# A change to a kernel

A Trainium2 kernel in Tile. Each change is traced through the code before it is run; then its result is given, and at the end why.

## The inputs

From the reference program:

~~~python
D_MODEL = 1024
BATCH = 1
SEQ = 512
DEPTH = 2
DEC_BATCH = 8
DEC_SEQ = 8
PAST_LEN = 2048
PAGE_SIZE = 128
RET_HEADS = 8
RET_DK = 64
RET_DV = 128
RET_CHUNK = 128
SWA_HEADS = 8
SWA_KV_HEADS = 2
SWA_GROUP = SWA_HEADS // SWA_KV_HEADS
SWA_HD = 64
WINDOW = 128
MEM_HEADS = 4
MEM_HD = 128
N_MEM = 256
D_FF = 4 * D_MODEL
ROPE_THETA = 10000.0
LN_EPS = 1e-5
GN_EPS = 1e-5
ALPHA = (2 * DEPTH) ** 0.25
BETA = (8 * DEPTH) ** -0.25
RET_QK_W = RET_HEADS * RET_DK
RET_V_W = RET_HEADS * RET_DV
SWA_Q_W = SWA_HEADS * SWA_HD
SWA_KV_W = SWA_KV_HEADS * SWA_HD
MEM_W = MEM_HEADS * MEM_HD
IN_WIDTHS = (RET_QK_W, RET_QK_W, RET_V_W, RET_V_W, SWA_Q_W, SWA_KV_W, SWA_KV_W, MEM_W, D_MODEL, D_MODEL, D_MODEL)
IN_IS_VALUE = (False, False, True, False, False, False, True, False, False, False, False)
IN_W = sum(IN_WIDTHS)
IN_OFFSETS = [int(o) for o in np.cumsum(IN_WIDTHS)[:-1]]
kernel_name = 'hybrid_retention_sinkswa_memxattn_step'
F32 = jnp.float32
~~~

The reference program's inputs, by name, type and shape:

~~~text
x_prompt: float32 [1, 512, 1024]
x_sample: float32 [8, 8, 1024]
state_ret: float32 [2, 8, 8, 64, 128]
cache_swa_k: float32 [2, 8, 128, 2, 64]
cache_swa_v: float32 [2, 8, 128, 2, 64]
cache_mem_k: float32 [2, 8, 256, 4, 128]
cache_mem_v: float32 [2, 8, 256, 4, 128]
mem_prompt: float32 [1, 256, 1024]
w_in: float32 [2, 1024, 7424]
w_br_ret: float32 [2, 1024, 1024]
w_br_swa: float32 [2, 512, 1024]
w_br_mem: float32 [2, 512, 1024]
w_out: float32 [2, 1024, 1024]
w_mem_kv: float32 [2, 1024, 1024]
attn_sinks: float32 [2, 8]
ret_gn_g: float32 [2, 8, 128]
ln1_g: float32 [2, 1024]
ln1_b: float32 [2, 1024]
w_up: float32 [2, 1024, 4096]
w_down: float32 [2, 4096, 1024]
ln2_g: float32 [2, 1024]
ln2_b: float32 [2, 1024]
~~~

## The kernel

This version passes the check below. Parts that the changes do not touch are left out, as marked.

~~~python
import numpy as np
import concourse.bass as bass
import concourse.bacc as bacc
import concourse.tile as tile
from concourse import mybir
from concourse.bass_utils import run_bass_kernel_spmd
F32 = mybir.dt.float32
F32R = mybir.dt.float32r
I32 = mybir.dt.int32
AF = mybir.ActivationFunctionType
ALU = mybir.AluOpType
AX = mybir.AxisListType
PSUM = bass.MemoryType.PSUM
DRAM = bass.MemoryType.DRAM
P = 128
D = 1024
SEQ = 512
DEPTH = 2
NB = 8
NT = 8
PAST = 2048
EPS = 1e-5
ALPHA = (2 * DEPTH) ** 0.25
NG = {"A": 256, "B": 320}
OFF = {"A": 0, "B": 256}
TOK = SEQ + NB * NT
UNITS = 154
SKEW_WO = 8
SKEW_UP = 8
LOOK = 24.0
EARLY = 0.6
EARLY_PE = -0.9
LEAD = 4.0
DN_SKEW = 7
START = 3
UPB = 2
STEP = 2
FAST = ((0, "A"), (0, "B"), (16, "A"), (16, "B"))
FAST_S = FAST
WARM = 8
XFROM = 5
XFLEX = True
XLANE = 2
N_A = 25
N_B = 15
SHUF = [(i + 16) % 32 for i in range(32)]
NEG = -1.0e30
COLS = dict(zip(
    ("rq", "rk", "rv", "rg", "sq", "sk", "sv", "mq", "gr", "gs", "gm"),
    (0, 512, 1024, 2048, 3072, 3584, 3712, 3840, 4352, 5376, 6400)))
def head_perm():
    n = np.arange(64)
    q, r = n // 32, n % 32
    return np.where(r < 16, q * 16 + r, 32 + q * 16 + (r - 16))
def gammas():
    return 1.0 - np.exp2(-5.0 - np.arange(8, dtype=np.float64))
def unit_order():
    o = [("mk", m) for m in range(4)] + [("mv", i) for i in range(4)]
    for p in range(4):
        o += [("rk", p), ("rq", p), ("rv", p, 0), ("rv", p, 1), ("rg", 2 * p), ("rg", 2 * p + 1)]
    o += [("sv", 0), ("sk", 0)] + [("sq", m) for m in range(4)]
    for m in range(8):
        o += [("gr", m), ("br", m)]
    o += [("mq", m) for m in range(4)]
    for g, b in (("gs", "bs"), ("gm", "bm")):
        for i in range(4):
# ... lines 67 to 71 left out
def pack_weights(w_in, w_br_ret, w_br_swa, w_br_mem, w_out, w_mem_kv, w_up, w_down):
# ... lines 73 to 77 left out
    def full(w, cols):
        return w[:, cols].reshape(8, P, P).transpose(1, 0, 2)
    def half(w, i):
        a = w[:, i * 256:(i + 1) * 256].reshape(4, P, 2, P)
        return a.transpose(1, 2, 0, 3).reshape(P, 8, P)
    for l in range(DEPTH):
        wb_swa = w_br_swa[l][swa_rows]
        for u, key in enumerate(order):
            k, m = key[0], key[1]
            if k in ("rq", "rk"):
# ... lines 88 to 92 left out
            elif k == "sk":
                v = full(w_in[l], COLS[k] + np.concatenate([perm, 64 + perm]))
            elif k in ("sv", "rg", "mq", "gr", "gs", "gm"):
                v = full(w_in[l], COLS[k] + m * P + np.arange(P))
            elif k == "rv":
# ... lines 98 to 100 left out
                v = a.transpose(1, 0, 2).reshape(P, 8, P)
            elif k == "mk":
                v = full(w_mem_kv[l], m * P + np.arange(P))
            elif k == "mv":
                a = w_mem_kv[l][m * 256:(m + 1) * 256, 512:].reshape(2, P, 512)
                v = a.transpose(1, 0, 2).reshape(P, 8, P)
# ... lines 107 to 120 left out
def make_consts():
# ... lines 122 to 125 left out
    pos = np.concatenate([np.arange(SEQ), np.tile(PAST + np.arange(NT), NB)]).astype(np.float32)
# ... lines 127 to 134 left out
    rope = np.stack([np.tile(cosT, (2, 1)), np.tile(sinT, (2, 1))], 1).astype(np.float32)
# ... lines 136 to 174 left out
    c["mm"] = np.tile(mm.reshape(1, 128).astype(np.float64), (P, 1))
    off, parts, o = {}, [], 0
# ... lines 177 to 181 left out
def mm_us(n):
    return n / 2400.0 + 0.0025
# ... lines 184 to 210 left out
def dn_skew(l):
    return 8 if l == DEPTH - 1 else DN_SKEW
class Clock:
    HOP = 0.15
    def __init__(self):
        self.te = dict.fromkeys(("tensor", "vector", "scalar", "gpsimd", "sync", "dma"), 0.0)
        self.mem = {}
    @property
    def now(self):
        return self.te["tensor"]
    @staticmethod
    def span(ap):
        step, rows = ap.ap[0]
        lo, p0 = ap.offset % step, ap.offset // step
        return lo, lo + sum((n - 1) * abs(st) for st, n in ap.ap[1:]) + 1, p0, p0 + rows
    def last(self, ap, kinds, eng=None):
        lo, hi, p0, p1 = self.span(ap)
        t = 0.0
        for l, h, q0, q1, kind, end, e in self.mem.get(ap.tensor.name, ()):
            if kind in kinds and l < hi and lo < h and q0 < p1 and p0 < q1:
                t = max(t, end if e == eng and (kind == "r" or eng == "tensor") else end + self.HOP)
        return t
    def note(self, ap, kind, end, eng):
        lo, hi, p0, p1 = self.span(ap)
        m = self.mem.setdefault(ap.tensor.name, [])
        if kind == "w":
            m[:] = [x for x in m if not (lo <= x[0] and x[1] <= hi and p0 <= x[2] and x[3] <= p1)]
        else:
            m[:] = [x for x in m if x[4] == "w" or x[6] != eng or x[:4] != (lo, hi, p0, p1)]
        m.append((lo, hi, p0, p1, kind, end, eng))
    def ready(self, aps):
        return max(self.last(a, "w") for a in aps)
    def free(self, name):
        return max((x[5] for x in self.mem.get(name, ())), default=0.0) + self.HOP
# ... lines 245 to 281 left out
    def __init__(self, eng, name, clock):
        self.eng, self.name, self.clock = eng, name, clock
    def __getattr__(self, fn):
        f = getattr(self.eng, fn)
        if fn == "preload_act_table_set":
            return f
        def timed(*a, **kw):
            r = f(*a, **kw)
            aps = [x for x in list(a) + [v for k, v in kw.items() if k != "accum_out"] if hasattr(x, "free_size")]
            local = [x for x in aps if x.space != DRAM]
            if local:
                self.clock.op(self.name, fn, local[0], local[1:], kw, aps[0].space == DRAM)
            return r
        return timed
class Engines:
    def __init__(self, nc, clock):
        for k in ("tensor", "vector", "scalar", "gpsimd", "sync"):
            setattr(self, k, Timed(getattr(nc, k), k, clock))
# ... lines 300 to 302 left out
    def __init__(self, clock):
        self.t = 0.0
        self.clock = clock
        self.gens = []
        self.tick = None
        self.late = []
    def add(self, gen, lane=0):
        self.gens.append([gen, self.clock.now, lane])
        self.gens.sort(key=lambda r: r[2])
    def later(self, fn, wait, *aps):
        self.late.append((self.t + wait, fn, aps))
    def flush(self, upto=None):
        due = [x for x in self.late if upto is None or x[0] <= upto or self.ok(x[2])]
        self.late = [x for x in self.late if x not in due]
        for _, f, _ in due:
            f()
    def ok(self, cond):
        if isinstance(cond, float):
            return cond <= self.clock.now
        return self.clock.ready(cond) - (EARLY_PE if isinstance(cond, Pe) else EARLY) <= self.clock.now
# ... lines 323 to 338 left out
    def step(self, rec):
        try:
            v = next(rec[0])
            rec[1] = self.clock.now + v if isinstance(v, float) else v
        except StopIteration:
            self.gens.remove(rec)
    def finish(self, gen):
        for rec in list(self.gens):
            while rec[0] is gen and rec in self.gens:
                self.step(rec)
    def drain(self):
        self.flush()
        while self.gens:
            busy = set()
            for rec in list(self.gens):
                if rec[2] in busy:
                    continue
                busy.add(rec[2])
                self.step(rec)
class Builder:
    def __init__(self, nc, tc, I, O, coff, pools):
        self.tc, self.I, self.O, self.coff = tc, I, O, coff
        self.clock = Clock()
        self.nc = Engines(nc, self.clock)
        self.sb, self.ps, self.dr = pools
        self.n = 0
        self.fill = Filler(self.clock)
# ... lines 366 to 373 left out
        self.fill.tick = self.tick
    def tile(self, shape, dt=F32, tag="A", bufs=None):
        self.n += 1
        bufs = bufs or {"A": N_A, "B": N_B}[tag]
        return self.sb.tile(shape, dt, tag=tag, name=f"{tag}{self.n}", bufs=bufs)
    def dram(self, shape):
        self.n += 1
        return self.dr.tile(shape, F32, tag=f"d{self.n}", name=f"d{self.n}", bufs=1)
    def bank(self, tag):
        self.n += 1
        t = self.ps.tile([P, 512], F32, tag=tag, name=f"p{tag}{self.n}", bufs={"g": 3, "a": 5}[tag])
        if tag == "g":
            self.banks.append(t.tensor.name)
            if len(self.banks) > 3:
                te = self.clock.te
                te["tensor"] = max(te["tensor"], self.clock.free(self.banks[-4]))
        return t
    def u(self, n=320):
        return self.tile([P, 320], tag="u", bufs=5)[:, :n]
    def tt(self):
        return self.tile([P, 320], tag="t", bufs=4)
    def small(self, n, tag):
        return self.tile([P, n], tag=tag, bufs=2)
    def warm(self):
        self.qz = self.tile([P, 2, 320], tag="qz", bufs=1)
        for e in range(2):
            self.nc.vector.memset(self.qz[:, e], 0.0)
        ps = self.bank("a")
        for _ in range(WARM):
            self.nc.tensor.matmul(ps[:, 0:128], lhsT=self.qz[:, 0, 0:128], rhs=self.qz[:, 0, 0:128], start=True,
                                  stop=True)
        t = self.small(2, "rr")
        self.nc.scalar.activation(t, self.qz[:, 0, 0:2], AF.Exp)
    def consts(self):
        self.ones = self.tile([P, P], F32R, tag="ones", bufs=1)
        t = self.u(P)
        self.nc.vector.memset(t, 1.0 / D)
        self.nc.scalar.copy(self.ones, t)
        w = self.I["cst"].shape[1]
        self.cst = self.tile([P, w], tag="cst", bufs=1)
        self.rope = self.tile([P, 2, TOK], tag="rope", bufs=1)
        self.par = self.tile([P, DEPTH, 52], tag="par", bufs=1)
    def c(self, name, rows=P):
        a, b = self.coff[name]
        return self.cst[:rows, a:b]
    def soonest(self, choices, *ins):
        c = self.clock
        t = max([c.now] + [c.ready((i,)) for i in ins])
        return getattr(self.nc, min(choices, key=lambda x: max(c.te[x[0]], t) + x[1])[0])
    def pick(self, *ins, bias=0.0):
        n = ins[0].free_size()
        return self.soonest((("vector", 0.068 + n / 960.0 + bias), ("gpsimd", 0.15 + n / 480.0)), *ins)
    def rounded(self, hi, src):
        n = src.free_size()
        e = self.soonest((("scalar", 0.094 + n / 1200.0), ("vector", 0.2 + n / 1920.0)), src)
        (e.copy if e is self.nc.scalar else e.tensor_copy)(hi, src)
    def split_into(self, hi, lo, src, flexible=False):
        if flexible:
            self.rounded(hi, src)
        else:
            self.nc.scalar.copy(hi, src)
        e = self.pick(hi) if flexible else self.nc.vector
        e.tensor_tensor(lo, src, hi.bitcast(F32), ALU.subtract)
    def fetch(self, u):
        self.raw[u] = self.tile([P, 8, P], tag="A")
        self.nc.sync.dma_start(self.raw[u], self.I["wall"][u])
        if u >= XFROM:
            next(self.between, lambda: None)()
    def split(self, u):
# ... lines 443 to 451 left out
        hi = self.tile([P, 8, P], F32R)
        lo = self.tile([P, 8, P], F32R, tag=tl)
        self.split_into(hi, lo, raw, True)
        self.w[u] = (hi, lo)
    def tick(self):
        n, u = len(self.use), self.split_next
        if u >= n or u - self.done > self.cap or self.use[u] > self.fill.t + LOOK:
            return
        c = self.clock
        urgent = self.use[u] < self.fill.t + LEAD
        if urgent or c.te["scalar"] < c.now + 0.3 and (u not in self.raw or c.ready((self.raw[u],)) < c.now):
            self.feed()
    def feed(self):
        while self.dma_next <= min(self.split_next + 2, len(self.use) - 1):
            self.fetch(self.dma_next)
            self.dma_next += 1
        self.split(self.split_next)
        self.split_next += 1
    def run(self, steps, cap=3):
        self.cap = cap
        last = {}
        for i, (units, *_) in enumerate(steps):
            for u in units:
                last[u] = i
        for i, (units, fn, tick) in enumerate(steps):
            while units and self.split_next <= max(units):
                self.feed()
            fn()
            for u in units:
                if last[u] == i:
                    self.done = max(self.done, u)
                    self.w.pop(u, None)
            if tick:
                self.fill.advance(tick)
    def gemm(self, ps, u, slots, xs):
        hi, lo = self.w[u]
        mm = self.nc.tensor.matmul
        n = len(slots)
        cols = ps.shape[1]
        for i, s in enumerate(slots):
            xh, xl = xs(i)
            mm(ps, lhsT=hi[:, s, :], rhs=xh, start=(i == 0), stop=False)
            mm(ps, lhsT=lo[:, s, :], rhs=xh, start=False, stop=False)
            mm(ps, lhsT=hi[:, s, :], rhs=xl, start=False, stop=(i == n - 1))
            if i % 2 and i < n - 1:
                self.fill.advance(6 * mm_us(cols))
    def mstep(self, u, g, X, evac, slots=range(8), base=0):
        n = NG[g]
        def fn():
            ps = self.bank("g")[:, :n]
            self.gemm(ps, u, list(slots), lambda i: (X[g]["h"][i // 4][:, i % 4, :], X[g]["l"][i // 4][:, i % 4, :]))
            evac(g, ps)
        return ([u], fn, 6 * mm_us(n))
    def both(self, u, X, evac, slots=range(8)):
        return [self.mstep(u, g, X, evac, slots) for g in "AB"]
    def pair_tiles(self, dt=F32):
        return {"A": self.tile([P, 4, 256], dt, tag="A"), "B": self.tile([P, 4, 320], dt, tag="B")}
    def feat_tiles(self, nt):
        r = {}
        for g in "AB":
            r[g] = {"h": [], "l": []}
            for k in "hl":
                for j in range(nt):
                    r[g][k].append(self.tile([P, 4, NG[g]], F32R, tag=g))
        return r
    def load_x(self, X):
        sync = self.nc.sync
        raws = []
        def part(g, j):
            raw = self.tile([P, 4, NG[g]], tag=g)
            sync.dma_start(raw, self.I["xT"][:, 4 * j:4 * j + 4, OFF[g]:OFF[g] + NG[g]])
            raws.append((g, raw))
        def const(*names):
            for k in names:
                sync.dma_start(getattr(self, k), self.I[k])
        todo = [lambda: part("A", 0), lambda: part("A", 1), lambda: const("cst"), lambda: part("B", 0),
                lambda: part("B", 1), lambda: const("rope", "par")]
        def split():
            for i in range(4):
                while i >= len(raws):
                    yield 0.5
                g, raw = raws[i]
                yield (raw,)
                X.setdefault(g, {"h": [], "l": []})
                h = self.tile([P, 4, NG[g]], F32R, tag=g)
                lo = self.tile([P, 4, NG[g]], F32R, tag=g)
                self.split_into(h, lo, raw, XFLEX)
                X[g]["h"].append(h)
                X[g]["l"].append(lo)
        self.between = iter(todo)
        return split()
    def load_mem(self, M):
        M["h"] = [self.tile([P, 4, 256], F32R) for _ in range(2)]
        M["l"] = [self.tile([P, 4, 256], F32R) for _ in range(2)]
        raws = [self.tile([P, 4, 256]) for _ in range(2)]
        for j in range(2):
            self.nc.scalar.dma_start(raws[j], self.I["memT"][:, 4 * j:4 * j + 4, :])
        for j in range(2):
            yield (raws[j],)
            self.split_into(M["h"][j], M["l"][j], raws[j])
    def start(self):
        M = self.M = {}
        mem = [self.tile([P, 4, 256]) for _ in range(2)]
        M["h"] = [self.tile([P, 4, 256], F32R) for _ in range(2)]
        M["l"] = [self.tile([P, 4, 256], F32R) for _ in range(2)]
        raw = [self.tile([P, 8, P]) for _ in range(START)]
        for u in range(START):
            self.w[u] = (self.tile([P, 8, P], F32R), self.tile([P, 8, P], F32R))
        parts = []
# ... lines 561 to 567 left out
        for h, o, r, src in parts:
            self.nc.sync.dma_start(r, src)
        for h, o, r, src in parts:
# ... lines 571 to 575 left out
    def first(self, evac):
        M = self.M
# ... lines 578 to 591 left out
    def rsqrt(self, out, v, n):
        V = self.nc.vector
        i = self.tile([P, n], I32, tag="gn", bufs=2)
        a = self.tile([P, n], F32, tag="gn", bufs=2)
        V.tensor_scalar(i, v.bitcast(I32), 1, None, ALU.logical_shift_right)
        V.tensor_scalar(out.bitcast(I32), i, -1.0, float(0x5F3759DF), ALU.mult, ALU.add)
        for _ in range(3):
            V.tensor_tensor(a, out, out, ALU.mult)
            V.scalar_tensor_tensor(a, a, -0.5, v, ALU.mult, ALU.mult)
            V.scalar_tensor_tensor(out, a, 1.5, out, ALU.add, ALU.mult)
    def norm_ev(self, g, y, l, gi, eps, out, scale=None, bias=1.0):
        nc = self.nc
        V, S, T, G = nc.vector, nc.scalar, nc.tensor, nc.gpsimd
# ... lines 605 to 607 left out
        def gb(q):
            return self.par[:, l, gi + q:gi + q + 1], self.par[:, l, gi + 8 + q:gi + 9 + q]
        def mean(ps, src, fast=True):
            if not fast or out is None and g == "A":
                yield Pe((src,))
                T.matmul(ps, lhsT=self.ones.bitcast(F32), rhs=src, start=True, stop=True)
                return
            yield (src,)
            hi, lo = (self.tt()[:, :n].bitcast(F32R) for _ in range(2))
            self.split_into(hi, lo, src, True)
            yield Pe((lo,))
            for i, x in enumerate((hi, lo)):
                T.matmul(ps, lhsT=self.ones, rhs=x, start=(i == 0), stop=(i == 1))
        def shift():
            pm = self.bank("a")[:, :n]
            yield from mean(pm, st["acc"], (gi, g) in FAST_S)
            yield (pm,)
            st["c"] = self.u(n)
            V.tensor_scalar(st["c"], pm, 4.0, None, ALU.mult)
            cb = st["c"].unsqueeze(1).to_broadcast([P, 4, n])
            self.pick(y[1], st["c"], bias=bias).tensor_tensor(y[1], y[1], cb, ALU.subtract)
        def half():
            c = st.pop("c")
            V.tensor_tensor(y[0], y[0], c.unsqueeze(1).to_broadcast([P, 4, n]), ALU.subtract)
            sq = self.tile([P, 4, n], tag=g)
            S.activation(sq, y[0], AF.Square)
            yield (sq,)
            V.scalar_tensor_tensor(st["acc"], c, -4.0, st["acc"], ALU.mult, ALU.add)
            self.pick(sq[:, 0:2], sq[:, 2:4], bias=bias).tensor_tensor(sq[:, 0:2], sq[:, 0:2], sq[:, 2:4], ALU.add)
            self.pick(sq[:, 0], sq[:, 1], bias=bias).tensor_tensor(sq[:, 0], sq[:, 0], sq[:, 1], ALU.add)
            self.pick(st["s2"], sq[:, 0], bias=bias).tensor_tensor(st["s2"], st["s2"], sq[:, 0], ALU.add)
        def last():
# ... lines 640 to 643 left out
            t = self.tile([P, 320], tag="ln", bufs=2)[:, :n]
# ... lines 645 to 652 left out
            r0 = self.tile([P, 320], tag="ln", bufs=2)[:, :n]
# ... lines 654 to 660 left out
            a = self.tile([P, 320], tag="ln", bufs=2)[:, :n]
# ... lines 662 to 666 left out
            def mult(i):
                j, k = pieces[i]
                if i == 2 and out is not None:
                    V.tensor_tensor(y[1], y[1], mb, ALU.subtract)
                e = G if i == 3 and out is None else V
                e.tensor_tensor(y[j][:, k], y[j][:, k], rb, ALU.mult)
                return y[j][:, k]
            def affine(q, dst, src, eng):
                gam, bet = gb(q)
                if eng is S:
                    S.activation(dst, src, AF.Identity, scale=gam, bias=bet)
                else:
                    V.tensor_scalar(dst, src, gam, bet, ALU.mult, ALU.add)
            def end(i):
                j, k = pieces[i]
                for q in (k.start, k.start + 1):
                    affine(4 * j + q, y[j][:, q], y[j][:, q], V)
                h = out[g]["h"][j][:, k]
                self.pick(y[j][:, k], h).tensor_tensor(out[g]["l"][j][:, k], y[j][:, k], h.bitcast(F32), ALU.subtract)
            if out is not None:
                out[g]["h"] += [self.tile([P, 4, n], F32R, tag=g) for _ in range(2)]
                out[g]["l"] += [self.tile([P, 4, n], F32R, tag=g) for _ in range(2)]
# ... lines 689 to 713 left out
        def ev(m, ps):
# ... lines 715 to 721 left out
            if m == 0:
                st["acc"] = self.tile([P, n], tag="acc" + g, bufs=1)
# ... lines 724 to 731 left out
            if m == 4:
                st["s2"] = self.tile([P, 512], tag={"A": "s", "B": "rc"}[g], bufs=1)[:, :n]
# ... lines 734 to 751 left out
    def rope_evac(self, ps, out, o, n):
        V = self.nc.vector
        sh = self.u(n)
        V.stream_shuffle(sh, ps, SHUF)
        V.tensor_tensor(out, ps, self.rope[:, 0, o:o + n], ALU.mult)
        V.tensor_tensor(sh, sh, self.rope[:, 1, o:o + n], ALU.mult)
        V.tensor_tensor(out, out, sh, ALU.add)
    def retention(self, l, p, qk, rv, sg, GR):
        nc = self.nc
        V, S, T = nc.vector, nc.scalar, nc.tensor
# ... lines 762 to 764 left out
        rc = self.tile([P, 512], tag="rc", bufs=1)
        nc.gpsimd.dma_start(rc, self.I["rc"][p])
        s0 = self.tile([P, 2, 512])
# ... lines 768 to 771 left out
        v2 = self.tile([P, 2, 256], F32R)
        self.split_into(v2[:64, 0], v2[:64, 1], rv[:64, 4, :])
        S.copy(v2[64:], v2[:64])
        vz = [self.tile([P, 2, 4, P], F32R) for _ in range(2)]
# ... lines 776 to 780 left out
        Pt = self.tile([P, 2, 4, P])
# ... lines 782 to 804 left out
        kq = self.tile([P, 2, 512])
# ... lines 806 to 809 left out
        ks = self.tile([64, 512])
# ... lines 811 to 814 left out
        kz = self.tile([P, 256], F32R)
# ... lines 816 to 836 left out
        s = self.tile([P, 4, P], tag="s", bufs=1)
# ... lines 838 to 854 left out
        ps = [self.bank("a"), self.bank("a")]
# ... lines 856 to 886 left out
        gn = self.tile([P, 2, 4, P])
        gs = self.tile([P, P], tag="u", bufs=5)
# ... lines 889 to 899 left out
        wt = self.tile([P, 2, 512])
        ws = self.tile([P, 2, 64], tag="ws", bufs=1)
# ... lines 902 to 904 left out
        ps = [self.bank("a"), self.bank("a")]
# ... lines 906 to 915 left out
        for src, g_, a, b in ((wt[:, :, 0:256], "A", 0, 256), (wt[:, :, 256:512], "B", 0, 256), (ws, "B", 256, 320)):
# ... lines 917 to 920 left out
    def softmax_swa(self, sb, ng, w, sink, mtag):
        nc = self.nc
        V, S = nc.vector, nc.scalar
# ... lines 924 to 948 left out
    def hi_lo(self, hi, lo, src):
        self.nc.scalar.copy(hi, src)
        yield (hi,)
        e = self.nc.vector if src.space == PSUM else self.pick(src, hi)
        e.tensor_tensor(lo, src, hi.bitcast(F32), ALU.subtract)
    def swa_prompt(self, l, c, sq, sk, sv, SW):
        nc = self.nc
        V, S, T = nc.vector, nc.scalar, nc.tensor
# ... lines 957 to 962 left out
        sb = [self.tile([P, 4, w]) for _ in range(2)]
        if c:
            qs = self.tile([P, 2, 4, P], F32R)
            kt = self.tile([P, 2, 2, 256], F32R)
# ... lines 967 to 971 left out
            for kv in range(2):
                r, o = slice(kv * 64, kv * 64 + 64), slice(64 - kv * 64, 128 - kv * 64)
                V.tensor_tensor(kt[r, kv, 1], sk[r, ks], kt[r, kv, 0].bitcast(F32), ALU.subtract)
                V.tensor_tensor(qs[o, kv], sq[g][r, :, a:a + P], qs[r, kv].bitcast(F32), ALU.subtract)
            yield (kt[64:, 1, 1],)
            for kv in range(2):
                r, o = slice(kv * 64, kv * 64 + 64), slice(64 - kv * 64, 128 - kv * 64)
                S.copy(kt[o, kv], kt[r, kv])
        for kv in range(2):
            r = slice(kv * 64, kv * 64 + 64)
            if c:
                yield Pe((qs[:, kv], kt[:, kv]))
            pss = [self.bank("a"), self.bank("a")]
            for h in range(4):
                o = pss[h // 2][:, h % 2 * w:(h % 2 + 1) * w]
                if c:
                    for j in range(2):
                        T.matmul(o, lhsT=qs[:, kv, h, :], rhs=kt[:, kv, j, :], start=(j == 0), stop=(j == 1))
                else:
                    T.matmul(o, lhsT=sq[g][r, h, a:a + P], rhs=sk[r, ks], start=True, stop=True)
            for ip in range(2):
                yield (pss[ip],)
                V.scalar_tensor_tensor(sb[kv][:, 2 * ip:2 * ip + 2, :],
                                       pss[ip][:, :2 * w].rearrange("p (i k) -> p i k", i=2),
                                       0.125, mask.unsqueeze(1).to_broadcast([P, 2, w]), ALU.mult, ALU.add)
        if c:
            del qs, kt
        del pss
        yield from self.softmax_swa(sb, 4, w, self.par[:, l, 40:48], "sw")
        pT = {}
        for kb in range(kb0, 2):
            pT[kb] = self.tile([P, 2, 512])
            pss = [self.bank("a"), self.bank("a")]
            for kv in range(2):
                o = (kb - kb0) * P
                for i in range(4):
                    T.transpose(pss[kv][:, i * P:(i + 1) * P], sb[kv][:, i, o:o + P], ident)
            yield (pss[0],)
            V.tensor_copy(pT[kb][:, 0, :], pss[0])
            yield (pss[1],)
            S.copy(pT[kb][:, 1, :], pss[1])
        del sb, pss
        yield Pe((pT[1],))
        ps = self.bank("a")
        for kb in range(kb0, 2):
            for kv in range(2):
                T.matmul(ps[kv * 64:kv * 64 + 64, :], lhsT=sv[:, c - 1 + kb, kv * 64:kv * 64 + 64],
                         rhs=pT[kb][:, kv, :], start=(kb == kb0), stop=(kb == 1))
        yield (ps,)
        yield from self.hi_lo(SW[g]["h"][0][:, :, a:a + P], SW[g]["l"][0][:, :, a:a + P],
                              ps.rearrange("p (i q) -> p i q", i=4))
    def swa_sample(self, l, sq, sk, sv, SW):
        nc = self.nc
        V, S, T = nc.vector, nc.scalar, nc.tensor
        ident = self.c("ident")
        kc = self.tile([P, 8, P])
        nc.gpsimd.dma_start(kc, self.I["swk"][l])
        vc = self.tile([P, 8, P])
        nc.gpsimd.dma_start(vc, self.I["swv"][l])
        sb = self.tile([P, 4, 160])
        qs = self.tile([P, 8, 32], tag="u", bufs=5)
        V.tensor_copy(qs.rearrange("p b (g t) -> p b g t", g=4),
                      sq["B"][:, :, 256:320].rearrange("p g (b t) -> p b g t", b=8))
        yield Pe((kc, qs))
        pss = [self.bank("a"), self.bank("a")]
        for kv in range(2):
            r = slice(kv * 64, kv * 64 + 64)
            for f in range(2):
                for b4 in range(4):
                    b = f * 4 + b4
                    qa = qs[r, b, :]
                    for rhs, o, n in ((kc[r, b, :], 0, P), (sk[r, 512 + f * 32:544 + f * 32], P, 32)):
                        T.matmul(pss[kv][b4 * 32:b4 * 32 + 32, f * 160 + o:f * 160 + o + n], lhsT=qa, rhs=rhs,
                                 start=True, stop=True, tile_position=(kv * 64, b4 * 32))
        for kv in range(2):
            yield (pss[kv],)
            V.scalar_tensor_tensor(sb[:, 2 * kv:2 * kv + 2, :], pss[kv][:, :320].rearrange("p (f k) -> p f k", f=2),
                                   0.125, self.c("sm").unsqueeze(1).to_broadcast([P, 2, 160]), ALU.mult, ALU.add)
        del pss
        yield from self.softmax_swa([sb], 4, 160, self.par[:, l, 48:52], "ss")
        pc = self.tile([P, 4, P])
        pn = self.tile([64, 2, P])
        ps = self.bank("a")
# ... lines 1055 to 1058 left out
        yield (ps, p2)
        S.copy(pc, ps.rearrange("p (j q) -> p j q", j=4))
        for kv in range(2):
            for f in range(2):
                V.tensor_copy(pn[f * 32:f * 32 + 32, kv, :], p2[:32, (2 * kv + f) * P:(2 * kv + f + 1) * P])
        del ps, p2
        yield Pe((pc, pn, vc))
        for f in range(2):
            po = self.bank("a")
            fr = slice(f * 32, f * 32 + 32)
            for kv in range(2):
                d = slice(kv * 64, kv * 64 + 64)
                T.matmul(po[d, 0:P], lhsT=sv[fr, 4, d], rhs=pn[fr, kv, :], start=True, stop=False,
                         tile_position=(f * 32, kv * 64))
                for b4 in range(4):
                    o = b4 * 32
                    T.matmul(po[d, o:o + 32], lhsT=vc[:, f * 4 + b4, d], rhs=pc[:, 2 * kv + f, o:o + 32],
                             start=False, stop=(b4 == 3))
            yield (po,)
            o = po[:, 0:P].rearrange("p (b g t) -> p g b t", b=4, g=4)
            cs = slice(256 + f * 32, 288 + f * 32)
            hi = SW["B"]["h"][0][:, :, cs].rearrange("p g (b t) -> p g b t", b=4)
            lo = SW["B"]["l"][0][:, :, cs].rearrange("p g (b t) -> p g b t", b=4)
            yield from self.hi_lo(hi, lo, o)
    def mem_prompt(self, h, mq, mk, mv, ME):
        nc = self.nc
        V, S, T = nc.vector, nc.scalar, nc.tensor
        ident = self.c("ident")
        sc = 128.0 ** -0.5
        p = self.tile([P, 4, 256])
        m = self.small(4, "mm")
        den = self.small(4, "md")
        yield Pe((mk,))
        pss = [self.bank("a"), self.bank("a")]
        for c in range(4):
            T.matmul(pss[c // 2][:, c % 2 * 256:(c % 2 + 1) * 256], lhsT=mq["AB"[c // 2]][:, h, c % 2 * P:(c % 2 + 1) * P],
                     rhs=mk[:, h, :], start=True, stop=True)
        for cp in range(2):
            yield (pss[cp],)
            V.tensor_reduce(m[:, 2 * cp:2 * cp + 2], pss[cp].rearrange("p (i k) -> p i k", i=2), AX.X, ALU.max)
        V.tensor_scalar(m, m, -sc, None, ALU.mult)
        yield (m,)
        for c in range(4):
            S.activation(p[:, c], pss[c // 2][:, c % 2 * 256:(c % 2 + 1) * 256], AF.Exp, bias=m[:, c:c + 1], scale=sc,
                         accum_out=den[:, c:c + 1])
            if c % 2:
                yield (den[:, c:c + 1],)
        del pss
        V.reciprocal(den, den)
        for c in range(4):
            V.tensor_scalar(p[:, c], p[:, c], den[:, c:c + 1], None, ALU.mult)
        yield Pe((p,))
        pT = self.tile([P, 2, 512])
        pss = [self.bank("a"), self.bank("a")]
        for kb in range(2):
            for c in range(4):
                T.transpose(pss[kb][:, c * P:(c + 1) * P], p[:, c, kb * P:(kb + 1) * P], ident)
        yield (pss[0],)
        V.tensor_copy(pT[:, 0, :], pss[0])
        yield (pss[1],)
        S.copy(pT[:, 1, :], pss[1])
        del pss, p
        yield Pe((pT, mv))
        ps = self.bank("a")
        for kb in range(2):
            T.matmul(ps, lhsT=mv[:, kb, h * P:(h + 1) * P], rhs=pT[:, kb, :], start=(kb == 0), stop=(kb == 1))
        yield (ps,)
        for i, g in enumerate("AB"):
            yield from self.hi_lo(ME[g]["h"][0][:, h, 0:256], ME[g]["l"][0][:, h, 0:256], ps[:, i * 256:(i + 1) * 256])
    def mem_load(self, name, l, b):
        t = self.tile([P, 4, 256] if name == "mck" else [P, 2, 512])
        self.nc.gpsimd.dma_start(t, self.I[name][l, b])
        return t
    def mem_ahead(self, kt, l, f):
        kt += [self.mem_load("mck", l, f * 4 + b) for b in range(2)]
        yield 0.0
    def mem_sample(self, kt, l, f, mq, ME):
        nc = self.nc
        V, S, T = nc.vector, nc.scalar, nc.tensor
        ident = self.c("ident")
        sc = 128.0 ** -0.5
        mm = self.c("mm").rearrange("p (b c) -> p b c", b=4)
        qz = self.tile([P, 4, 4, 32], tag="B")
        for b in range(4):
            V.tensor_tensor(qz[:, b], mq["B"][:, :, 256 + f * 32:288 + f * 32],
                            mm[:, b].unsqueeze(1).to_broadcast([P, 4, 32]), ALU.mult)
        ps = self.bank("a")
        for b in range(4):
            yield Pe((kt[b], qz))
            for h in range(4):
                T.matmul(ps[h * 32:h * 32 + 32, 0:256], lhsT=qz[:, b, h, :], rhs=kt[b][:, h, :],
                         start=(b == 0), stop=(b == 3), tile_position=(0, h * 32))
            if b < 2:
# ... lines 1152 to 1155 left out
        p = self.tile([P, 256], tag="u", bufs=5)
# ... lines 1157 to 1160 left out
        S.activation(p, ps[:, 0:256], AF.Exp, bias=m, scale=sc, accum_out=den)
        yield Pe((p,))
        V.reciprocal(den, den)
        ps = self.bank("a")
        for kb in range(2):
            T.transpose(ps[:, kb * P:(kb + 1) * P], p[:, kb * P:(kb + 1) * P], ident)
        pz = self.tile([P, 2, 4, P], tag="B")
        for kb in range(2):
            yield (ps[:, kb * P:(kb + 1) * P],)
            for b in range(4):
                V.tensor_tensor(pz[:, kb, b].rearrange("p (h c) -> p h c", h=4),
                                ps[:, kb * P:(kb + 1) * P].rearrange("p (h c) -> p h c", h=4),
                                mm[:, b].unsqueeze(1).to_broadcast([P, 4, 32]), ALU.mult)
        po = self.bank("a")
        for b in range(4):
            yield Pe((vt[b], pz))
            for kb in range(2):
                for h in range(4):
                    T.matmul(po[h * 32:h * 32 + 32, 0:P], lhsT=pz[:, kb, b, h * 32:h * 32 + 32],
                             rhs=vt[b][:, kb, h * P:(h + 1) * P], start=(b == 0 and kb == 0),
                             stop=(b == 3 and kb == 1), tile_position=(0, h * 32))
            if b < 2:
                vt.append(self.mem_load("mcv", l, f * 4 + b + 2))
        o = self.tile([P, P], tag="u", bufs=5)
        yield (po,)
        V.tensor_scalar(o, po[:, 0:P], den, None, ALU.mult)
        yield Pe((o,))
        ps = self.bank("a")
        T.transpose(ps[:, 0:P], o, ident)
# ... lines 1190 to 1193 left out
    def layer(self, l, X, pre):
        nc = self.nc
        V, S, T = nc.vector, nc.scalar, nc.tensor
        ident = self.c("ident")
        uid = {k: l * UNITS + i for i, k in enumerate(unit_order())}
        M = self.M
        mk = self.tile([P, 4, 256])
        mv = self.tile([P, 2, 512])
        mkd = self.dram([P, 4, 256])
        mvd = self.dram([P, 2, 512])
        if l == 0:
            self.xs = self.dram([P, 8, TOK])
        steps = []
        def mk_ev(m, ps):
            S.copy(mk[:, m, :], ps)
        def mk_step(m):
            def fn():
                ps = self.bank("g")[:, :256]
                self.gemm(ps, uid["mk", m], list(range(8)),
                          lambda i: (M["h"][i // 4][:, i % 4, :], M["l"][i // 4][:, i % 4, :]))
                mk_ev(m, ps)
            return ([uid["mk", m]], fn, 6 * mm_us(256))
        if l == 0:
            steps.append(self.first(mk_ev))
        steps += [mk_step(m) for m in range(0 if l else START, 4)]
        mvps = {}
        def mv_step(i):
            def fn():
                if i == 0:
                    mvps[0], mvps[1] = self.bank("g"), self.bank("g")
                hi, lo = self.w[uid["mv", i]]
                hi = hi.rearrange("p (k a) c -> p k (a c)", k=2)
                lo = lo.rearrange("p (k a) c -> p k (a c)", k=2)
# ... lines 1227 to 1236 left out
                if i == 3:
                    for t in range(2):
                        S.copy(mv[:, t, :], mvps[t])
                    nc.gpsimd.dma_start(self.O["mv"][l], mv)
                    nc.gpsimd.dma_start(mvd, mv)
                    nc.gpsimd.dma_start(mkd, mk)
            return ([uid["mv", i]], fn, 6 * mm_us(512))
        steps += [mv_step(i) for i in range(4)]
        def mk_out():
            for kb in range(2):
                yield Pe((mk, self.cst))
                ps = self.bank("a")
                for h in range(4):
                    T.transpose(ps[:, h * P:(h + 1) * P], mk[:, h, kb * P:(kb + 1) * P], ident)
                t = self.tile([P, 512], tag="B")
                yield (ps,)
                S.copy(t, ps)
                nc.gpsimd.dma_start(self.O["mk"][l, :, kb], t)
# ... lines 1255 to 1257 left out
        GR = {g: {"h": [], "l": []} for g in "AB"}
        xs = self.tile([P, 8, P], F32R)
        def stack():
            for j in range(2):
                for i, k in enumerate("hl"):
                    S.copy(xs[:, 4 * j:4 * j + 4, 64 * i:64 * i + 64], X["B"][k][j][:, :, 256:320])
        for p in range(4):
            if p % 2 == 0:
                for g in "AB":
                    for k in "hl":
                        GR[g][k].append(self.tile([P, 4, NG[g]], F32R, tag=g))
            qk = self.tile([P, 2, TOK], tag="B")
            rv = self.tile([P, 5, 256], tag="B")
            sg = self.tile([P, 2, TOK], tag="B")
            steps = []
            def rope_ev(idx, qk=qk):
                def ev(g, ps):
                    self.rope_evac(ps, qk[:, idx, OFF[g]:OFF[g] + NG[g]], OFF[g], NG[g])
                return ev
            steps += self.both(uid["rk", p], X, rope_ev(1)) + self.both(uid["rq", p], X, rope_ev(0))
            if p == 0 and l:
                s_ = steps
                steps = [s_[0], s_[2], s_[1], s_[3]]
            def rv_step(ts, p=p, rv=rv):
                us = [uid["rv", p, 0], uid["rv", p, 1]]
                def fn():
                    ps = self.bank("g")
                    for n, t in enumerate(ts):
                        g = "A" if t < 2 else "B"
                        a = t * P - OFF[g]
# ... lines 1288 to 1303 left out
                    if ts[0] < 4:
                        S.copy(rv[:, ts[0]:ts[-1] + 1, :], ps.rearrange("p (t c) -> p t c", c=256))
                    else:
                        t = self.u(256)
                        S.copy(t[:64], ps[64:, :256])
                        V.tensor_tensor(rv[:64, 4, :], ps[:64, :256], t[:64], ALU.add)
                return (us, fn, 0.0)
# ... lines 1311 to 1313 left out
            def rg_ev(e, sg=sg):
                def ev(g, ps):
                    t = self.tt()[:, :NG[g]]
                    S.activation(t, ps, AF.Tanh, scale=0.5)
                    V.scalar_tensor_tensor(sg[:, e, OFF[g]:OFF[g] + NG[g]], t, 1.0, ps, ALU.add, ALU.mult)
                return ev
# ... lines 1320 to 1322 left out
            self.fill.add(self.retention(l, p, qk, rv, sg, GR), 3)
        del xs
        steps = []
        skv = self.tile([P, TOK + 5 * P], tag="B")
# ... lines 1327 to 1329 left out
        def sv_ev(g, ps):
            n = NG[g]
            t = self.u(n)
            S.copy(t, ps)
            def gen():
                yield Pe((t,))
                pt = self.bank("a")
                for i in range(2):
# ... lines 1338 to 1349 left out
        def sk_ev(g, ps):
            o = OFF[g]
            self.rope_evac(ps, sk[:, o:o + NG[g]], o, NG[g])
            if g == "B":
                def gen():
                    yield Pe((sk[:, 384:576],))
                    pt = self.bank("a")
                    T.transpose(pt[:, 0:P], sk[:, 384:512], ident)
                    T.transpose(pt[:64, P:2 * P], sk[:, 512:576], ident)
                    t = self.u(256)
                    yield (pt[:, 0:P],)
                    V.tensor_copy(t[:, 0:P], pt[:, 0:P])
                    V.tensor_copy(t[:64, P:256], pt[:64, P:256])
                    nc.gpsimd.dma_start(self.O["swk_p"][l], t[:, 0:P])
                    nc.gpsimd.dma_start(self.O["swk_s"][l], t[:64, P:256])
                self.fill.add(gen(), 2)
        steps += self.both(uid["sv", 0], X, sv_ev) + self.both(uid["sk", 0], X, sk_ev)
        for m in range(4):
            def sq_ev(g, ps, m=m):
                self.rope_evac(ps, sq[g][:, m, :], OFF[g], NG[g])
            steps += self.both(uid["sq", m], X, sq_ev)
        self.run(steps)
        self.fill.drain()
        mg = [self.pair_tiles(), self.pair_tiles()]
        SW = self.feat_tiles(1)
        for c in range(4):
            self.fill.add(self.swa_prompt(l, c, sq, sk, sv, SW), 3)
        self.fill.add(self.swa_sample(l, sq, sk, sv, SW), 3)
        ts = {}
        def gate_ev(m):
            def ev(g, ps):
                t = self.tt()[:, :NG[g]]
                S.activation(t, ps, AF.Tanh, scale=0.5)
                ts[m, g] = t
            return ev
        def br_ev(m):
            def ev(g, ps):
                V.scalar_tensor_tensor(mg[m // 4][g][:, m % 4, :], ts.pop((m, g)), 1.0, ps, ALU.add, ALU.mult)
            return ev
        steps = []
        for m in range(8):
            steps += self.both(uid["gr", m], X, gate_ev(m)) + self.both(uid["br", m], GR, br_ev(m))
        self.run(steps, 3)
        del GR
        mk, mv = self.tile([P, 4, 256]), self.tile([P, 2, 512])
        nc.scalar.dma_start(mk, mkd)
        nc.scalar.dma_start(mv, mvd)
        mq = self.pair_tiles()
        steps = []
        for m in range(4):
            def mq_ev(g, ps, m=m):
                S.copy(mq[g][:, m, :], ps)
            steps += self.both(uid["mq", m], X, mq_ev)
        self.run(steps)
        self.fill.drain()
        ME = self.feat_tiles(1)
        mem = []
        for f in range(2):
            kt = []
            mem += [self.mem_prompt(2 * f, mq, mk, mv, ME), self.mem_ahead(kt, l, f),
                    self.mem_prompt(2 * f + 1, mq, mk, mv, ME), self.mem_sample(kt, l, f, mq, ME)]
        for gen in mem:
            self.fill.add(gen, 3)
        def add_ev(m, final=None):
            def ev(g, ps):
                w = self.u(NG[g])
                V.scalar_tensor_tensor(w, ts.pop((m, g)), 1.0, ps, ALU.add, ALU.mult)
                dst = mg[m // 4][g][:, m % 4, :]
                if final is None:
                    V.tensor_tensor(dst, dst, w, ALU.add)
                else:
                    V.tensor_tensor(w, dst, w, ALU.add)
                    h = final[g]["h"][m // 4][:, m % 4, :]
                    S.copy(h, w)
                    lo = final[g]["l"][m // 4][:, m % 4, :]
                    self.fill.later(lambda: V.tensor_tensor(lo, w, h.bitcast(F32), ALU.subtract), 1.5, h)
            return ev
        steps = []
# ... lines 1428 to 1432 left out
        self.run(steps)
        del SW
        M2 = self.feat_tiles(2)
        y = {}
        def load_y():
            src = self.I["xT"] if l == 0 else self.xs
            for g in "AB":
                y[g] = [self.tile([P, 4, NG[g]], tag=g) for _ in range(2)]
                for j in range(2):
                    nc.scalar.dma_start(y[g][j], src[:, 4 * j:4 * j + 4, OFF[g]:OFF[g] + NG[g]])
# ... lines 1443 to 1452 left out
        self.run(steps)
        del ME
        def skewed(keys, src, ev, skew, order="AB"):
            n = len(keys) - skew
            r = []
            for m in range(n):
                r += self.both(uid[keys[m]], src, ev(m))
            for g in order:
                r += [self.mstep(uid[keys[m]], g, src, ev(m)) for m in range(n, len(keys))]
            return r
        S.preload_act_table_set("natural_log_exp_and_others")
        X1 = {g: {"h": [], "l": []} for g in "AB"}
        n1 = {g: self.norm_ev(g, y[g], l, 0, 4 * EPS, X1, 2 * ALPHA) for g in "AB"}
        def wo_ev(m):
            def ev(g, ps):
                if (m, g) == (7, "B"):
                    self.fill.finish(n1["A"].st["last"])
                n1[g](m, ps)
            return ev
        self.run(skewed([("wo", m) for m in range(8)], M2, wo_ev, SKEW_WO), SKEW_WO + 1)
        del M2
        X2 = None if l == DEPTH - 1 else {g: {"h": [], "l": []} for g in "AB"}
        for c in range(4):
            H = self.feat_tiles(2)
            def up_ev(m, H=H):
                def ev(g, ps):
                    r = self.u(NG[g])
                    S.activation(r, ps, AF.Relu)
                    h = H[g]["h"][m // 4][:, m % 4, :]
                    S.activation(r, r, AF.Square)
                    self.rounded(h, r)
                    lo = H[g]["l"][m // 4][:, m % 4, :]
                    self.fill.later(lambda: self.pick(r, h).tensor_tensor(lo, r, h.bitcast(F32), ALU.subtract),
                                    4.0 if m < 6 else 1.5, h)
                return ev
            steps = []
            if c == 0:
                for g in "AB":
                    steps += [self.lazy(uid["up", c, m], g, X1, up_ev(m), n1) for m in range(SKEW_UP)]
                for m in range(SKEW_UP, 8):
                    steps += [self.lazy(uid["up", c, m], g, X1, up_ev(m), n1) for g in "AB"]
                self.run(steps, SKEW_UP)
                self.fill.drain()
# ... lines 1496 to 1502 left out
            def ev(m, c=c):
                def e(g, ps):
                    yt = y[g][m // 4][:, m % 4, :]
                    if c == 0:
                        V.scalar_tensor_tensor(yt, yt, ALPHA, ps, ALU.mult, ALU.add)
                    else:
                        V.tensor_tensor(yt, yt, ps, ALU.add)
                return e
# ... lines 1511 to 1524 left out
    def lazy(self, u, g, X, evac, norm):
        n = NG[g]
        def fn():
            self.fill.finish(norm[g].st["last"])
            self.mstep(u, g, X, evac)[1]()
        return ([u], fn, 6 * mm_us(n))
def kernel(**inputs):
# ... lines 1532 to 1569 left out
    I = {k: nc.dram_tensor("in_" + k, v.shape, F32, kind="ExternalInput").ap() for k, v in ar.items()}
    O = {k: nc.dram_tensor("out_" + k, s, F32, kind="ExternalOutput").ap() for k, s in outs.items()}
    with tile.TileContext(nc) as tc:
        with tc.tile_pool(name="sb", bufs=1) as sb, tc.tile_pool(name="ps", bufs=1, space=PSUM) as ps, \
                tc.tile_pool(name="dr", bufs=1, space=bass.MemoryType.DRAM) as dr:
            with tc.manual_schedule():
                B = Builder(nc, tc, I, O, coff, (sb, ps, dr))
# ... lines 1577 to 1579 left out
                X = {}
                B.fill.add(B.load_x(X), XLANE)
                B.start()
                for l in range(DEPTH):
                    X = B.layer(l, X, [])
# ... lines 1585 to 1593 left out
    mk = o["mk"].transpose(0, 2, 1, 3).reshape(DEPTH, 1, 256, 4, P)
    mv = o["mv"].transpose(0, 2, 1, 3).reshape(DEPTH, 1, 256, 4, P)
# ... lines 1596 to 1603 left out
~~~

## The check

Each version is built for the chip and then run in the instruction-level simulator with its race detector on. The run must end, and the outputs must be finite and agree with the reference within bounds. A version can fail by a data race, a semaphore race, a deadlock, NaN or inf, wrong values, a read of memory that it has not written, or a refusal by the build. The simulator fills memory that was never written with NaN and refuses most reads of bytes that still belong to an earlier tile. Tile gives a tile its slot at its first write; tiles of one tag take their slots in the order in which the code first writes them, while other ready work may be reordered; a deadlock over slots is found when the kernel is built. The race detector takes semaphore waits and drains, with what follows from them, as order. Queue order serves between TensorE's matmuls and transposes, except in the row-tile case below; on another engine it does not order a compute instruction's write after an earlier compute instruction's read, whatever the distance. It also counts as data races, when nothing orders them, two engines on one PSUM bank and 32-partition quadrant, reads included; two matmuls from different row tiles of one tiling mode into one bank and quadrant; and two Pool instructions in which different Q7 cores both read or both write the same 16 partitions, the cores being counted from each operand's start partition. A wait on an engine's compute instruction covers its earlier compute instructions. Most reads of SBUF or PSUM bytes last written under another tensor's name are refused, padding included.

## Change 1, to the kernel above

~~~diff
--- before.py
+++ after.py
@@ -28,8 +28,8 @@
 SKEW_WO = 8
 SKEW_UP = 8
 LOOK = 24.0
-EARLY = 0.6
-EARLY_PE = -0.9
+EARLY = 0.4
+EARLY_PE = -0.8
 LEAD = 4.0
 DN_SKEW = 7
 START = 3
@@ -1085,14 +1085,22 @@
         V, S, T = nc.vector, nc.scalar, nc.tensor
         ident = self.c("ident")
         sc = 128.0 ** -0.5
-        p = self.tile([P, 4, 256])
         m = self.small(4, "mm")
         den = self.small(4, "md")
-        yield Pe((mk,))
+        q = self.tile([P, 2, 512], F32R)
+        for i, g in enumerate("AB"):
+            src, hi = mq[g][:, h, 0:256], q[:, 0, i * 256:(i + 1) * 256]
+            self.rounded(hi, src)
+            yield (hi,)
+            self.pick(src, hi).tensor_tensor(q[:, 1, i * 256:(i + 1) * 256], src, hi.bitcast(F32), ALU.subtract)
+        yield Pe((q, mk[1]))
         pss = [self.bank("a"), self.bank("a")]
         for c in range(4):
-            T.matmul(pss[c // 2][:, c % 2 * 256:(c % 2 + 1) * 256], lhsT=mq["AB"[c // 2]][:, h, c % 2 * P:(c % 2 + 1) * P],
-                     rhs=mk[:, h, :], start=True, stop=True)
+            for i, (a, b) in enumerate(((0, 0), (0, 1), (1, 0))):
+                T.matmul(pss[c // 2][:, c % 2 * 256:(c % 2 + 1) * 256], lhsT=q[:, a, c * P:(c + 1) * P],
+                         rhs=mk[b][:, h, :], start=(i == 0), stop=(i == 2))
+        del q
+        p = self.tile([P, 4, 256])
         for cp in range(2):
             yield (pss[cp],)
             V.tensor_reduce(m[:, 2 * cp:2 * cp + 2], pss[cp].rearrange("p (i k) -> p i k", i=2), AX.X, ALU.max)
@@ -1108,20 +1116,24 @@
         for c in range(4):
             V.tensor_scalar(p[:, c], p[:, c], den[:, c:c + 1], None, ALU.mult)
         yield Pe((p,))
-        pT = self.tile([P, 2, 512])
         pss = [self.bank("a"), self.bank("a")]
         for kb in range(2):
             for c in range(4):
                 T.transpose(pss[kb][:, c * P:(c + 1) * P], p[:, c, kb * P:(kb + 1) * P], ident)
-        yield (pss[0],)
-        V.tensor_copy(pT[:, 0, :], pss[0])
-        yield (pss[1],)
-        S.copy(pT[:, 1, :], pss[1])
-        del pss, p
-        yield Pe((pT, mv))
+        del p
+        pT = [self.tile([P, 2, 512], F32R) for _ in range(2)]
+        for kb in range(2):
+            yield (pss[kb],)
+            self.rounded(pT[0][:, kb], pss[kb])
+            yield (pT[0][:, kb],)
+            V.tensor_tensor(pT[1][:, kb], pss[kb], pT[0][:, kb].bitcast(F32), ALU.subtract)
+        del pss
+        yield Pe((pT[1], mv[1]))
         ps = self.bank("a")
         for kb in range(2):
-            T.matmul(ps, lhsT=mv[:, kb, h * P:(h + 1) * P], rhs=pT[:, kb, :], start=(kb == 0), stop=(kb == 1))
+            for i, (a, b) in enumerate(((0, 0), (0, 1), (1, 0))):
+                T.matmul(ps, lhsT=mv[b][:, kb, h * P:(h + 1) * P], rhs=pT[a][:, kb, :], start=(kb == 0 and i == 0),
+                         stop=(kb == 1 and i == 2))
         yield (ps,)
         for i, g in enumerate("AB"):
             yield from self.hi_lo(ME[g]["h"][0][:, h, 0:256], ME[g]["l"][0][:, h, 0:256], ps[:, i * 256:(i + 1) * 256])
@@ -1391,9 +1403,17 @@
             steps += self.both(uid["gr", m], X, gate_ev(m)) + self.both(uid["br", m], GR, br_ev(m))
         self.run(steps, 3)
         del GR
-        mk, mv = self.tile([P, 4, 256]), self.tile([P, 2, 512])
-        nc.scalar.dma_start(mk, mkd)
-        nc.scalar.dma_start(mv, mvd)
+        mk, mv = [], []
+        def mem_parts():
+            for parts, src in ((mk, mkd), (mv, mvd)):
+                t = self.tile(src.shape)
+                nc.scalar.dma_start(t, src)
+                parts += [self.tile(src.shape, F32R, tag=k) for k in ("AB" if src is mvd else "BB")]
+                yield (t,)
+                self.rounded(parts[0], t)
+                yield (parts[0],)
+                self.pick(t, parts[0]).tensor_tensor(parts[1], t, parts[0].bitcast(F32), ALU.subtract)
+        self.fill.add(mem_parts(), 2)
         mq = self.pair_tiles()
         steps = []
         for m in range(4):
~~~

### Trace

1. Hunks in order.
- Constants: `EARLY` 0.6 to 0.4, `EARLY_PE` -0.9 to -0.8. They touch only `Filler.ok`, that is, trace order.
- `mem_prompt` scores: new tag-A tile `q` [128,2,512] F32R holding hi and lo of `mq`. Three matmuls per chunk go into `pss` (tag "a"). `mk` becomes a list, and `p` is allocated later.
- `mem_prompt` values: `pT` becomes two tag-A F32R tiles. Six matmuls go into `ps`, and `mv` becomes a list.
- `layer`: generator `mem_parts` on lane 2 loads `mkd` and `mvd` into a tag-A tile `t`. It splits them into tags B,B (mk) and A,B (mv).

2. Are the lists filled before use? `self.fill.add(mem_parts(), 2)` comes before `self.run(steps)` and `self.fill.drain()`. `drain` loops `while self.gens`, so both trips finish and `mk[0..1]`, `mv[0..1]` are written before any `mem_prompt` is created. `mem_sample` takes `kt`, not `mk`. The closures `mk_ev`, `mv_step` and `mk_out` share the names, but they ran earlier (lines 1255 to 1257 are left out). `mkd` and `mvd` are written by the gpsimd DMAs at `i == 3`, under their own DRAM tile names, and Tile orders the reload after them.

3. Shapes. `mkd` is [128,4,256] and `mvd` is [128,2,512], 4096 bytes per partition each. A tag-A slot is 4096 bytes ([P,8,P] fp32). A tag-B slot is at least 5120 bytes ([P,4,320]). `q` and each `pT` take 2·512·4 = 4096 bytes. No slot grows, and N_A = 25, N_B = 15 are unchanged, so the SBUF total is the same.

4. Writers of `q`. For i=0, `q[:,0,0:256]` gets round(mq A[h]) and `q[:,1,0:256]` the remainder. For i=1, columns 256:512 come from `mq["B"][:, h, 0:256]`. Old c=2 read `mq["B"][:,h,0:128]`; new c=2 reads `q[:,a,256:384]`, the same tokens. c=3 reads 384:512, matching B 128:256. Every byte read is written first under the name `q`.

5. Score arithmetic. Pairs (a,b) = (0,0),(0,1),(1,0) give qh·kh + qh·kl + ql·kh. The dropped lo·lo term is second order in the rounding error. Both operands are F32R in SBUF, produced by a copy or subtract with an F32R output; the output is 256 fp32 columns, within a bank.

6. Do two groups in one bank clash? c=0 writes `pss[0][:,0:256]` with start at i=0 and stop at i=2. c=1 then starts on columns 256:512. The Trainium skill, "PSUM — Partial Sum Buffer", states that a first matmul clears bits and not data over the bank, and that matmuls complete in program order. No yield lies inside the loop, so c=0's three matmuls end before c=1 clears the bits. c=2 and c=3 behave the same way in `pss[1]`. All use K=128, a single row tile. The sums survive.

7. `pT` split. For kb=0, `rounded(pT[0][:,0], pss[0])` runs on ScalarE or VectorE, and then VectorE subtracts with one PSUM input and one SBUF input, both from partition 0. GpSimd is excluded here because the line uses `V` and `rounded` offers only scalar and vector. Can ScalarE's read and VectorE's read of `pss[0]` overlap? The subtract reads `pT[0][:, kb]`, the copy's output, so it waits for the copy to complete. kb=1 uses a different bank.

8. Value matmul. kb=0 gives mvh·pTh (start), mvl·pTh, mvh·pTl. kb=1 repeats this and stops at i=2. It is one group of six, with lhsT [128,128], rhs [128,512] and a whole-bank output. The layout matches the old two-matmul form, and `hi_lo` on `ps` is untouched.

9. `pick` sites. In `q` and `mem_parts` the operands are SBUF only and start at partition 0 over 128 partitions, so each Q7 core keeps its own 16 partitions. The subtract waits on the copy through its read of `hi`. The removed `V.tensor_copy`/`S.copy` pair and the two DMAs carried only Tile-generated waits, which are regenerated for the new accessors.

10. PSUM tag "a", 5 slots. Each `mem_prompt` still takes 2+2+1 banks, and all mem generators share lane 3. The transpose banks now live through two reads each, but the final `ps` takes the fifth slot. The next generator's banks wait on readers that were traced earlier.

11. Can tag B (15 slots) run out? Live in the `mq` phase: X B 4, `mg` B 2, SW B 2, `mq` B 1, giving 9. The new `mk[0]`, `mk[1]`, `mv[1]` bring it to 12. `mem_parts` can start while `swa_sample` is unfinished, with `skv` and `sq` B still live, giving 14. In the mem phase ME B adds 2 to the 12, giving 14, and `qz`/`pz` add one at a time, giving 15. `pz` is first written after the last matmul that reads `qz` is traced, so it can reuse that slot.

12. Step 11 stops short of the end of the mem phase. The mem generators run as fillers through the gs/bs steps. After that run comes `del SW` and `M2 = self.feat_tiles(2)`, with 4 B tiles, plus `y` B 2. M2 is first written in `add_ev(final)`, and by then the bm steps must have ME complete, so mk, mv, mq, qz and SW are finished. That leaves X 4, mg 2, ME 2, M2 4, y 2, giving 14. The order of those steps sits in lines 1428 to 1432 and 1443 to 1452, left out, as is `split`'s choice of `tl`. If `tl` can be B, weight tiles would add to the 15. On the printed lines the peak equals the limit and does not exceed it.

13. Tag A (25 slots) in the mem phase. X 4, mg 2, SW 2, mq 1, ME 2, `mv[0]` 1, giving 12, besides the weight, `kt` and `vt` tiles. Before the change mk and mv took two A slots, so one is freed. Within `mem_prompt`, `q` ends at the score matmuls before `p` is written, and `p` ends at the transposes before `pT` is written. The peak is the two `pT` tiles, one more than before, since the old `p` too ended at the transposes before `pT` was written; the freed slot makes up for it. `t` is transient, before ME exists. The A peak does not rise.

14. Constants. `EARLY` and `EARLY_PE` move the point where a generator resumes. Dependencies come from trace order. Within a generator the order is fixed, and `later` calls in `add_ev` fire through `ok` slightly later or at `self.t + wait`. The time bound of 1.5 is unchanged, so the subtract that reads `w` (tag u, 5 slots) is traced at the latest at the first `flush` after that bound. Which steps trace between them depends on `advance`, which is left out.

15. Weighing. No race, unwritten read, illegal operand or arithmetic fault follows from the printed lines. The riskiest new access is the second PSUM read of `pss[kb]`, closed by its operand `pT[0][:, kb].bitcast(F32)`. The largest remaining risk is a slot deadlock on tag B, whose count reaches 15 of 15 with `qz` live, followed by trace-order shifts from the new constants. Neither is certain on any schedule traced here. The forecast is a pass.

Verdict before the run: it passes the check (chance of passing: 66 in 100).

### Result

The version passed the check.

## Why change 1 passed

A near version deadlocked:

~~~text
DeadlockException: Deadlock detected!
Tile B716_5187 (needed by I-5188, InstTensorTensor from kernel.py::289) is waiting for a slot of tag 'B' of pool 'sb' (bufs=15); all of that tag's slots are held by B440_3103, B442_3105, B445_3108, B446_3109, B626_4516, B629_4526, B630_4527, B633_4564, B634_4565, B63_361, B64_362, B652_4757, B653_4758, B65_376, B66_377.
If the tiles on a line above must be live at the same time, raise bufs= for their tag or give some of them another tag.
  line 1592, in kernel: with tile.TileContext(nc) as tc:
~~~

From that version to this one:

~~~diff
--- before.py
+++ after.py
@@ -29,6 +29,6 @@
 SKEW_UP = 8
 LOOK = 24.0
-EARLY = 0.6
-EARLY_PE = -0.9
+EARLY = 0.4
+EARLY_PE = -0.8
 LEAD = 4.0
 DN_SKEW = 7
@@ -1409,5 +1409,5 @@
                 t = self.tile(src.shape)
                 nc.scalar.dma_start(t, src)
-                parts += [self.tile(src.shape, F32R, tag="B") for _ in range(2)]
+                parts += [self.tile(src.shape, F32R, tag=k) for k in ("AB" if src is mvd else "BB")]
                 yield (t,)
                 self.rounded(parts[0], t)
~~~

The tightest place is the slot count of tag "B", `N_B = 15`. The rule comes from the message: a tile waits for a slot of its tag, and the build deadlocks when all of them are held by tiles that must stay live.

During the memory attention the printed code keeps these B tiles live: `X` 4, `mg` 2, `SW` 2, `mq` 1 and `ME` 2, which makes 11. `mem_parts` adds the hi and lo tiles of `mk` and `mv`, read until the last `mem_prompt`, and `mem_sample(kt, l, f, mq, ME)` for f = 0 runs before that and needs `qz`, then `pz`, in tag "B".

The line `for k in ("AB" if src is mvd else "BB")` puts three of the four new tiles in B and `mv[0]` in A: 11 + 3 = 14, so one slot stays free for `qz`.

The near version has `tag="B"` for all four: 11 + 4 = 15. Its message shows B716_5187, needed by an InstTensorTensor, waiting with 15 holders listed. That tile is likely `qz`, first written by `V.tensor_tensor(qz[:, b], ...)`; the message does not name it. The near version also has other `EARLY` and `EARLY_PE` values, and a version with only the tag changed is not run. The pass is a simulator result and settles nothing about the chip.

The trace in hindsight. Step 11 decided it: 9 + 3 + 2 + 1 = 15 B slots, and the near version's fourth B tile makes 16.

Step 13 stands: recounted for `mem_prompt`, besides the weight, `kt` and `vt` tiles, tag A held 11 + 2 + 1 = 14 tiles before the change and holds 12 + 2 = 14 after it, or one more in each if `p` were still held when the `pT` tiles are written.

Steps 2, 12 and 14 rested on left-out lines (`mk_out`, `tl` in `split`, the gm/bm step order, `advance`). The pass settles that neither `tl` nor the new constants push tag B past 15. Step 15 named `pss[kb]` as riskiest access but ranked the B count as the largest risk.

To carry over. When a change adds long-lived hi/lo tiles to a shared pool tag, count the tiles of that tag live at the busiest phase, short-lived ones such as `qz` included, against its `bufs`. A count equal to `bufs` can build; here one tile more deadlocked.
